# Hybrid layer: gated recurrence, differential attention and gated output projections with caches

A Trainium2 kernel in Tile, and a series of changes to it. Each change is traced through the code, then its result is given.

The kernel normalises the tokens, runs the gated recurrence channel block by channel block, computes the attention projections, runs differential attention over stream and cached sample, and merges both branches into the output. `Stage` does the large projections as a seven-product scheme: `plan_w` and `plan_x` load and combine operands, split each into a high and a low float32r part, and `pair` or `sample` multiplies them on the tensor engine into PSUM. `run` works in ticks: tasks registered with `at` are written out when their tick comes, and from tick 0 on `manual_schedule` keeps the tensor, vector, scalar and GpSimd engines in that written order. Tiles come from rings such as `c`, `f` and `va`, weights from fifteen one-slot places handed out through `wfree`; a tile waits until a slot of its tag is released. DMAs on the sync queue load operands and store results, and Tile supplies the semaphores between engines.

## The inputs

The reference program's inputs, by name, type and shape:

~~~text
x_prompt: float32 [1, 2048, 1024]
x_sample: float32 [1, 64, 1024]
cache_k: float32 [1, 1, 4096, 8, 128]
cache_v: float32 [1, 1, 4096, 8, 128]
state_conv: float32 [1, 1, 3, 1024]
state_lru: float32 [1, 1, 1024]
norm_gain: float32 [1, 1024]
w_in: float32 [1, 1024, 8192]
conv_w: float32 [1, 4, 1024]
conv_b: float32 [1, 1024]
w_rg: float32 [1, 8, 128, 128]
b_rg: float32 [1, 1024]
w_ig: float32 [1, 8, 128, 128]
b_ig: float32 [1, 1024]
lru_lambda: float32 [1, 1024]
q_norm_gain: float32 [1, 64]
k_norm_gain: float32 [1, 64]
rel_bias: float32 [32, 8]
lam_q1: float32 [1, 64]
lam_k1: float32 [1, 64]
lam_q2: float32 [1, 64]
lam_k2: float32 [1, 64]
subln_gain: float32 [1, 128]
w_proj_a: float32 [1, 1024, 1024]
w_proj_b: float32 [1, 1024, 1024]
w_out: float32 [1, 1024, 1024]
~~~

## The kernel

This version passes the check below. Parts that the changes do not touch are left out, as marked.

~~~python
import math
from contextlib import ExitStack
import numpy as np
import concourse.bass as bass
import concourse.tile as tile
from concourse import mybir
from concourse.masks import make_identity
from concourse._compat import with_exitstack
F32 = mybir.dt.float32
F32R = mybir.dt.float32r
AF = mybir.ActivationFunctionType
ALU = mybir.AluOpType
AX = mybir.AxisListType
PSUM = bass.MemoryType.PSUM
DRAM = bass.MemoryType.DRAM
P = 128
D = 1024
KT = D // P
TP = 2048
TS = 64
T = TP + TS
NH = 8
DK = 64
PAST = 4096
EPS = 1e-6
LAM_INIT = 0.8 - 0.6 * math.exp(-0.3 * 0)
NEG = -1.0e30
BATCHES = [(0, 2), (2, 4), (4, 8), (8, 11), (11, 13), (13, 17)]
GROUPS = [(0, 512), (512, 512), (1024, 384), (1408, 384), (1792, 320)]
TOK = [(t * P, min(P, T - t * P)) for t in range((T + P - 1) // P)]
NT = len(TOK)
STRIP = 384
C_W, C_B, C_BR, C_BI, C_LAM, C_H0, C_ST, C_GN = 0, 4, 5, 6, 7, 8, 9, 12
NCH = 13
SLK = 3.0
LAG = 3
NSL = {"S0": 4, "S1": 2, "T0": 4, "T1": 2}
EPSP = 0.05
RW = "tile"
ORDER = [7, 0, 6, 1, 4, 2, 5, 3]
SP0 = 2
SP1 = 3
def newton(nc, y, v, tmp, steps):
    for _ in range(steps):
        nc.vector.scalar_tensor_tensor(tmp, y, -0.5, y, op0=ALU.mult, op1=ALU.mult)
        nc.vector.tensor_tensor(tmp, tmp, v, op=ALU.mult)
        nc.vector.scalar_tensor_tensor(y, tmp, 1.5, y, op0=ALU.add, op1=ALU.mult)
def mm3(nc, out, shi, slo, mhi, mlo, start, stop, more=False):
    kw = dict(skip_group_check=True) if more else {}
    nc.tensor.matmul(out, shi, mhi, start=start, stop=False, **kw)
    nc.tensor.matmul(out, shi, mlo, start=False, stop=False, **kw)
    nc.tensor.matmul(out, slo, mhi, start=False, stop=stop, **kw)
ITEMS = [(0, 1), (2,), (3,), "s", (4,), (5,), (6, 7)]
SLOTS = 61
class Stage:
    def __init__(self, nc, tc, c, name, ident, order, bufs, first=()):
        self.nc, self.ident = nc, ident
        self.tc, self.c, self.first = tc, c, first
        pool = lambda n, b, **kw: c.enter_context(tc.tile_pool(name=n + name, bufs=b, reuse_waits=RW, **kw))
        place = lambda i: pool(f"wq{i}_", 1, side="right")
        self.wq = [place(i) for i in range(7)]
        self.xr = pool("xr", 2, side="right")
        self.xo = pool("xo", 5, side="right")
        self.wq += [place(i) for i in range(7, 15)]
        self.wfree = list(order)
        self.bufs = bufs
        self.sb = pool("sb", 1)
        self.wk = pool("wk", 1) if name == "a" else None
        self.pm = pool("pm", 4, space=PSUM)
        self.pz = pool("pz", 2, space=PSUM)
        self.pt = pool("pt", 2, space=PSUM)
        self.now = -99
        self.tasks = {}
    def at(self, s, fn):
        self.tasks.setdefault(max(s, self.now), []).append(fn)
    def tick(self):
        todo = self.tasks.setdefault(self.now, [])
        while todo:
            todo.pop(0)()
        del self.tasks[self.now]
        self.now += 1
    def small(self, tag="c", dt=F32):
        return self.sb.tile([P, 512], dt, name="s" + tag, bufs=self.bufs[tag])
    def raw(self, nm):
        tag = {"S3": "A21", "A0": "A21", "A1": "A22"}.get(nm, nm)
        return self.xr.tile([P, 4, P], F32, name="x" + tag, bufs=4 if tag == "A22" else 2)
    def wtile(self, dt=F32, pick=None):
        good = [p for p in self.wfree if pick is not None and (p in self.first) == pick]
        i = good[0] if good else self.wfree[0]
        self.wfree.remove(i)
        return i, self.wq[i].tile([P, 4, 512], dt, name="w8")
    def plan_w(self, src, ws, b, pick):
        nc, q, at = self.nc, {}, self.at
        def load(nm, i):
            q[nm] = self.wtile(pick=pick)
            for k in range(0, 4, 2):
                nc.sync.dma_start(q[nm][1][:, k : k + 2, :], src[i, :, k : k + 2, :])
        def sub(dst, x, y, over=None):
            q[dst] = q[over] if over else self.wtile(pick=pick)
            for i in range(2):
                s = slice(2 * i, 2 * i + 2)
                nc.vector.tensor_tensor(q[dst][1][:, s, :], q[x][1][:, s, :], q[y][1][:, s, :], op=ALU.subtract)
        def cut(nm):
            at_, raw = q[nm]
            soon = pick if pick is None else nm in ("B11", "T1")
            (hi_at, hi), (lo_at, lo) = self.wtile(F32R, soon), self.wtile(F32R, soon)
            for i in range(2):
                s = slice(2 * i, 2 * i + 2)
                nc.scalar.copy(hi[:, s, :], raw[:, s, :])
                eng = nc.vector if i == 0 else nc.gpsimd
                eng.tensor_tensor(lo[:, s, :], raw[:, s, :], hi.bitcast(F32)[:, s, :], op=ALU.subtract)
            ws[nm] = hi, lo, (hi_at, lo_at)
            if nm != "T2":
                self.wfree.append(at_)
# ... lines 115 to 121 left out
        at(b - 1, lambda: (sub("T3", "B22", "B12", "B12"), sub("T4", "B21", "T2", "T2")))
        for i, nm in enumerate(("B21", "T3", "B22", "T4")):
            at(b + 2 * i, lambda nm=nm: cut(nm))
    def plan_x(self, src, item, xs, s, b):
        nc, q, at = self.nc, {}, self.at
        V, G = nc.vector, nc.gpsimd
        def load(nm, t, half):
            tn = TOK[t][1]
            q[nm] = self.raw(nm)
            nc.sync.dma_start(q[nm][:, :, :tn], src[t, :, half * 4 : half * 4 + 4, :tn])
        def add(eng, dst, x, y, op, over=None):
            q[dst] = q[over] if over else self.raw(dst)
            eng.tensor_tensor(q[dst], q[x], q[y], op=op)
        def hi(nm):
            o = self.xo.tile([P, 2, 4, P], F32R, name="x8")
            xs[nm] = o[:, 0], o[:, 1]
            nc.scalar.copy(xs[nm][0], q[nm])
        def lo(nm, eng):
            eng.tensor_tensor(xs[nm][1], q[nm], xs[nm][0].bitcast(F32), op=ALU.subtract)
        if item == "s":
            def both():
                o = self.xo.tile([P, 2, 4, P], F32R, name="x8")
                for i in range(2):
                    r = q[f"A{i}"][:, :, :TS]
                    xs[f"A{i}"] = o[:, i]
                    nc.scalar.copy(o[:, i, :, :TS], r)
                    V.tensor_tensor(o[:, i, :, TS:], r, o.bitcast(F32)[:, i, :, :TS], op=ALU.subtract)
            at(b - 5, lambda: (load("A0", NT - 1, 0), load("A1", NT - 1, 1)))
            at(b - 2, both)
            return
        u, v = item, item + 8
        at(b - 9, lambda: (load("A21", v, 0), load("A22", v, 1)))
        at(b - 8, lambda: (load("A11", u, 0), load("A12", u, 1)))
        at(b - 6, lambda: add(V, "S1", "A21", "A22", ALU.add))
        at(b - 5, lambda: (add(V, "S2", "S1", "A11", ALU.subtract), add(G, "S3", "A11", "A21", ALU.subtract, "A21")))
        at(b - 4, lambda: add(G, "S4", "A12", "S2", ALU.subtract))
        off = b - s[0]
        for nm, k, eng in zip(("A11", "S1", "S2", "A12", "S3", "S4", "A22"), s, (G, G, V, V, G, G, V)):
            at(k + off - 4, lambda nm=nm: hi(nm))
            at(k + off - 3, lambda nm=nm, eng=eng: lo(nm, eng))
    def product(self, out, a, b, start, stop, more=False):
        for kt in range(4):
            mm3(self.nc, out, a[0][:, kt, :], a[1][:, kt, :], b[0][:, kt, :], b[1][:, kt, :],
                start and kt == 0, stop and kt == 3, more)
    def pair(self, item, x, w, done):
        nc, V = self.nc, self.nc.vector
        bank = lambda: self.pm.tile([P, 512], F32, name="acc")
        def prod(out, a, b, first):
            self.product(out, x[a], w[b], first, True, not first)
            if item == 7:
                self.wfree.extend(w[b][2])
        bx, p1 = bank(), self.small()
        prod(bx, "A11", "B11", True)
        nc.scalar.copy(p1, bx)
        yield
        by, p5 = bank(), self.small()
# ... lines 178 to 184 left out
        bz = self.pz.tile([P, 512], F32, name="acz")
# ... lines 186 to 198 left out
        c21 = self.small()
        nc.scalar.copy(c21, bx)
        done(item + 8, 0, c21)
        yield
    def sample(self, x, w, done):
        nc = self.nc
        def product(out, a, b, start, stop):
            for kt in range(4):
                nc.tensor.matmul(out, a[:, kt, :], b[0][:, kt, :], start=start and kt == 0, stop=stop and kt == 3,
                                 skip_group_check=True)
                nc.tensor.matmul(out[:TS], a[:, kt, :TS], b[1][:, kt, :], start=False, stop=stop and kt == 3,
                                 skip_group_check=True)
        def out(half, bank):
            c = self.small()
            nc.scalar.copy(c, bank)
            part = self.small("f")
            nc.sync.dma_start(part[:TS], c[TS:])
            self.at(self.now + 3, lambda: (nc.vector.tensor_tensor(c[:TS], c[:TS], part[:TS], op=ALU.add),
                                           done(NT - 1, half, c)))
        bank = lambda: self.pm.tile([P, 512], F32, name="acc")
        b2 = bank()
        product(b2, x["A0"], w["B11"], True, False)
        self.tick()
        b1 = bank()
        product(b1, x["A0"], w["B11"], True, False)
        self.tick()
        product(b2, x["A0"], w["T1"], False, False)
        self.tick()
        product(b1, x["A1"], w["B21"], False, True)
        out(0, b1)
        self.tick()
        product(b2, x["A1"], w["B22"], False, True)
        out(1, b2)
        self.tick()
    def run(self, groups):
        plan, b = [], 0
        for g, (wsrc, xsrc, out) in enumerate(groups):
            ws = {}
            last = g == len(groups) - 1 and self.first
            self.plan_w(wsrc, ws, b, False if last else None)
            for its in ITEMS:
                n = len(its)
                gens = []
                for k, it in enumerate(its):
                    xs = {}
                    s = [b + i for i in range(5)] if it == "s" else [b + n * i + k for i in range(7)]
                    self.plan_x(xsrc, it, xs, s, s[0] - 1 if it == 4 else s[0])
                    gens.append((it, xs, ws, out, s))
                plan.append((gens, b))
                b += 5 if its == "s" else 7 * n
        self.now = -20
        while self.now < 0:
            self.tick() if self.now in self.tasks else self.skip()
        E = mybir.EngineType
        self.c.enter_context(self.tc.manual_schedule(engines={E.PE, E.DVE, E.Activation, E.Pool}))
        for items, b in plan:
            assert self.now == b
            gens = []
            for it, xs, ws, out, s in items:
                done = out(it, s)
                if it == "s":
                    self.sample(xs, ws, done)
                else:
                    gens.append(self.pair(it, xs, ws, done))
            for _ in range(7 if gens else 0):
                for g in gens:
                    next(g)
                    self.tick()
        while self.tasks:
            self.tick() if self.now in self.tasks else self.skip()
    def skip(self):
        self.now += 1
@with_exitstack
def stream_step_kernel(ctx, tc, I, O):
    nc = tc.nc
    dram = ctx.enter_context(tc.tile_pool(name="dram", bufs=1, space=DRAM))
    qh_d = dram.tile([NH, P, T], F32, name="qh_d")
    ql_d = dram.tile([NH, P, T], F32, name="ql_d")
    kh_d = dram.tile([NH, P, T], F32, name="kh_d")
    kl_d = dram.tile([NH, P, T], F32, name="kl_d")
    zb_d = dram.tile([NT, P, D], F32, name="zb_d")
    ga_d = dram.tile([NT, P, D], F32, name="ga_d")
    gb_d = dram.tile([NT, P, D], F32, name="gb_d")
    m1_d = dram.tile([NT, P, D], F32, name="m1_d")
    strip_d = dram.tile([NH, P * STRIP], F32, name="strip_d")
    xn_d = dram.tile([NT, P, KT, P], F32, name="xn_d")
    ya_d = dram.tile([NT, P, KT, P], F32, name="ya_d")
    yb_d = dram.tile([NT, P, KT, P], F32, name="yb_d")
    mt_d = dram.tile([NT, P, KT, P], F32, name="mt_d")
    kT_d, v_d = O["kT"], O["v"]
    cst = ctx.enter_context(tc.tile_pool(name="cst", bufs=1))
    ident = cst.tile([P, P], F32, name="ident")
    make_identity(nc, ident)
    vec = cst.tile([P, 4], F32, name="vec")
    nc.sync.dma_start(vec, I["vec"])
    chan = cst.tile([P, KT, NCH], F32, name="chan")
    nc.sync.dma_start(chan, I["chan"])
    ones = cst.tile([P, 2], F32, name="ones")
    nc.vector.memset(ones, 1.0)
    far = cst.tile([P, NH], F32, name="far")
    nc.sync.dma_start(far, I["far"].to_broadcast([P, NH]))
    neglam = cst.tile([P, 1], F32, name="neglam")
    negc = cst.tile([P, KT], F32, name="negc")
    halfc = cst.tile([P, KT], F32, name="halfc")
    gq = cst.tile([P, 1], F32, name="gq")
    gs = cst.tile([P, 1], F32, name="gs")
# ... lines 305 to 307 left out
    convo = cst.tile([P, KT, 2, 3], F32, name="convo")
    lruo = cst.tile([P, KT, 2], F32, name="lruo")
# ... lines 310 to 346 left out
    with ExitStack() as c1:
# ... lines 348 to 350 left out
        for g in range(5):
            xpool[g] = c1.enter_context(tc.tile_pool(name=f"xn{g}", reuse_waits=RW, side="right", bufs=1))
        def resident(g):
            gw = GROUPS[g][1]
            both = xpool[g].tile([P, 2 * KT * gw], F32R, name=f"x{g}")
            xh[g], xl[g] = (both[:, i * KT * gw : (i + 1) * KT * gw].rearrange("p (k t) -> p k t", k=KT)
                            for i in range(2))
        for g in range(3):
            resident(g)
        came = [xpool[g].tile([P, 2 * KT * GROUPS[g][1]], F32, name=f"x{g}") for g in (3, 4)]
        wp = c1.enter_context(tc.tile_pool(name="wp", reuse_waits=RW, bufs=6))
        ha = c1.enter_context(tc.tile_pool(name="ha", reuse_waits=RW, bufs=1))
        nm = c1.enter_context(tc.tile_pool(name="nm", reuse_waits=RW, bufs=2))
        gp = c1.enter_context(tc.tile_pool(name="gpb", reuse_waits=RW, bufs=1))
        xs = {}
        wr = c1.enter_context(tc.tile_pool(name="wr", reuse_waits=RW, bufs=2))
        hk = c1.enter_context(tc.tile_pool(name="hk", reuse_waits=RW, bufs=1))
        wk = c1.enter_context(tc.tile_pool(name="wkb", reuse_waits=RW, bufs=2))
        pm = c1.enter_context(tc.tile_pool(name="pmb", reuse_waits=RW, bufs=3, space=PSUM))
        pg = c1.enter_context(tc.tile_pool(name="pgb", reuse_waits=RW, bufs=2, space=PSUM))
        pt = c1.enter_context(tc.tile_pool(name="ptb", reuse_waits=RW, bufs=3, space=PSUM))
        gain = lambda kt: chan[:, kt, C_GN : C_GN + 1]
        def load_w1(i):
            ws = []
            for kt in range(0, KT, 4):
                raw = wr.tile([P, 512], F32, name="raw")
                nc.sync.dma_start(raw, I["w1b"][i, :, kt : kt + 4, :].rearrange("p k c -> p (k c)"))
                hi = wp.tile([P, 512], F32R, name="wh")
                lo = wp.tile([P, 512], F32R, name="wl")
# ... lines 380 to 387 left out
        def tokslice(t):
            t0, tn = TOK[t]
            for g, (g0, gw) in enumerate(GROUPS):
                if g0 <= t0 < g0 + gw:
                    return g, t0 - g0, tn
        def load_x(t):
# ... lines 394 to 398 left out
            elif t < 16:
                xt = wp.tile([P, 512], F32, name="wh"), wp.tile([P, 512], F32, name="wl")
            else:
                xt = gp.tile([P, D], F32, name="xt")
# ... lines 403 to 407 left out
        def norm_batch(a, b):
            ssq = nm.tile([P, 8], F32, name="ssq")
# ... lines 410 to 412 left out
            for t in range(a, b):
                g, o, tn = tokslice(t)
                for i in range(2):
                    junk = wk.tile([P, 512], F32, name="sz")
# ... lines 417 to 420 left out
            v = nm.tile([P, 4], F32, name="v0")[:, :n]
            nc.vector.tensor_tensor(v, ssq[:, 0:n], ssq[:, 4 : 4 + n], op=ALU.add)
            nc.vector.tensor_scalar(v, v, 1.0 / D, EPS, op0=ALU.mult, op1=ALU.add)
            y = nm.tile([P, 4], F32, name="y0")[:, :n]
            tmp = nm.tile([P, 4], F32, name="tmp0")[:, :n]
# ... lines 426 to 433 left out
        def turn_x(t):
            g, o, tn = tokslice(t)
            xt = xs.pop(t)
            for half in range(2):
                ptx = pt.tile([P, 4, P], F32, name="ptx")
# ... lines 439 to 444 left out
        def keep_x(t, half):
            g, o, tn = tokslice(t)
            ks = slice(half * 4, half * 4 + 4)
            raw = wr.tile([P, 4, P], F32, name="raw")
            nc.vector.tensor_tensor(
                raw[:, :, :tn], xh[g].bitcast(F32)[:, ks, o : o + tn], xl[g].bitcast(F32)[:, ks, o : o + tn], op=ALU.add
            )
            for j in range(4):
                nc.scalar.mul(raw[:, j, :tn], raw[:, j, :tn], gain(4 * half + j))
            nc.sync.dma_start(xn_d[t, :, ks, :tn], raw[:, :, :tn])
        def mm_part(acc, w, g, a, b, mid=None):
            for kt in range(KT):
                mm3(nc, acc[:, a:b], w[kt][0], w[kt][1], xh[g][:, kt, a:b], xl[g][:, kt, a:b], kt == 0, kt == KT - 1)
                if mid and kt == 3:
                    mid()
            tick[0] += 1
            while pend and pend[0][0] <= tick[0]:
                _, fn, args = pend.pop(0)
                fn(*args)
        bank = lambda: pm.tile([P, 512], F32, name="accb")
        def mm_grp(w, g, mid=None):
            acc = bank()
            mm_part(acc, w, g, 0, GROUPS[g][1], mid)
            return acc
        tick = [0]
        pend = []
        def hawk(n, wxa, wza, nxt):
            raw = wk.tile([P, 2, P], F32, name="rawg", bufs=1)
            nc.sync.dma_start(raw, I["wgate"][n])
            ghi = wk.tile([P, 2, P], F32R, name="ghi")
            glo = wk.tile([P, 2, P], F32R, name="glo")
# ... lines 476 to 479 left out
            def take_xa(g, px):
                gw = GROUPS[g][1]
                xa = wk.tile([P, 520], F32, name="xa")
# ... lines 483 to 486 left out
                if g < 4:
                    nc.scalar.copy(xa[:, 3 : 3 + gw], px[:, :gw])
                    st["prev"] = xa[:, gw : gw + 3]
                    L = gw
                else:
# ... lines 492 to 497 left out
                    L = 324
                xc = wk.tile([P, 512], F32, name="xc")
# ... lines 500 to 504 left out
                ch = wk.tile([P, 512], F32R, name="ch")
                cl = ha.tile([P, 512], F32R, name="cl")
# ... lines 507 to 509 left out
            def take_za(g, pz, SZ, off):
                gw = GROUPS[g][1]
                sz = wk.tile([P, 512], F32, name="sz")
# ... lines 513 to 520 left out
            for half in ((0, 1), (2, 3, 4)):
                R = hk.tile([P, 1092], F32, name="R")
                IX = hk.tile([P, 1092], F32, name="IX")
                SZ = hk.tile([P, 1092], F32, name="SZ")
                A = ha.tile([P, 1092], F32, name="A")
# ... lines 526 to 547 left out
        def gates(n, ghi, glo, ch, cl, xc, R, IX, off, L):
            cw = lambda j: chan[:, n, j : j + 1]
            pr = pg.tile([P, 512], F32, name="pr")
            mm3(nc, pr[:, :L], ghi[:, 0, :], glo[:, 0, :], ch[:, :L], cl[:, :L], True, True)
            nc.scalar.activation(R[:, off : off + L], pr[:, :L], AF.Sigmoid, bias=cw(C_BR))
            pi = pg.tile([P, 512], F32, name="pr")
            mm3(nc, pi[:, :L], ghi[:, 1, :], glo[:, 1, :], ch[:, :L], cl[:, :L], True, True)
            ig = wk.tile([P, 512], F32, name="sz")
            nc.scalar.activation(ig[:, :L], pi[:, :L], AF.Sigmoid, bias=cw(C_BI))
            nc.vector.tensor_tensor(IX[:, off : off + L], ig[:, :L], xc[:, :L], op=ALU.mult)
# ... lines 558 to 594 left out
        def norm_next(k):
            while ahead[0] < len(BATCHES) and BATCHES[ahead[0]][0] < k:
                norm_batch(*BATCHES[ahead[0]])
                ahead[0] += 1
        def turn_next():
            if seen[0] == 11:
                resident(3)
            if seen[0] == 14:
                resident(4)
            norm_next(seen[0] + 3)
            if seen[0] < NT:
                turn_x(seen[0])
                if 6 <= seen[0] < 9:
                    load_x(seen[0] + 5)
                seen[0] += 1
# ... lines 610 to 621 left out
        constants(hk.tile([P, 1092], F32, name="SZ"))
        hawk(0, w0, w1, turn_next)
        assert seen[0] == NT
        kept = [(t, h) for t in range(NT) for h in range(2)]
        def next_keep():
            if kept:
                keep_x(*kept.pop(0))
        for n in range(1, KT):
            hawk(n, load_w1(2 * n), load_w1(2 * n + 1), next_keep)
# ... lines 631 to 635 left out
    with ExitStack() as c:
        S = Stage(nc, tc, c, "a", ident, [2, 3, 0, 4, 5, 1, 6, 9, 8, 10, 11, 14, 12, 13, 7], dict(c=9, f=8), (0, 1, 2))
        at, small = S.at, S.small
        def out_v(item, b):
            def done(t, half, c):
                tn = TOK[t][1]
                nc.sync.dma_start(
                    v_d[2 * half : 2 * half + 2, :tn, t, :].rearrange("b p c -> p b c"),
                    c[:tn].rearrange("p (b c) -> p b c", b=2),
                )
            return done
        def out_gate(dst, silu):
            def out(item, b):
                def done(t, half, c):
                    tn = TOK[t][1]
                    sg = small("f") if silu else c
                    to = dst[t, :tn, 512 * half : 512 * half + 512]
                    def first():
                        nc.scalar.activation(sg[:tn], c[:tn], AF.Sigmoid)
                        if not silu:
                            nc.sync.dma_start(to, sg[:tn])
                    def second():
                        nc.vector.tensor_tensor(sg[:tn], sg[:tn], c[:tn], op=ALU.mult)
                        nc.sync.dma_start(to, sg[:tn])
                    at(S.now + 1, first)
                    if silu:
                        at(S.now + 2, second)
                return done
            return out
        def out_qk(h0):
            def out(item, b):
                got = []
                def done(t, half, c):
                    tn = TOK[t][1]
                    if len(got) == 0:
                        got.append(S.wk.tile([P, 16], F32, name="va", bufs=4))
                    v = got[0]
                    i = len(got) - 1
                    got.append((half, t, c))
                    sqv = small("f")
                    at(S.now + 1, lambda: nc.scalar.activation(sqv[:tn], c[:tn], AF.Square))
                    at(S.now + 2, lambda: nc.vector.tensor_reduce(
                        v[:tn, 8 * i : 8 * i + 8], sqv[:tn].rearrange("p (g d) -> p g d", d=DK), axis=AX.X, op=ALU.add
                    ))
                    if i == 0:
                        return
                    mine = got[1:]
                    del got[:]
                    tm = max(TOK[t_][1] for _, t_, _ in mine)
                    y = []
                    def root():
                        y.append(S.wk.tile([P, 16], F32, name="ya", bufs=2))
                        nc.vector.tensor_scalar(v[:tm], v[:tm], 1.0 / DK, EPS, op0=ALU.mult, op1=ALU.add)
                        nc.scalar.activation(y[0][:tm], v[:tm], AF.Sqrt)
                    def scale():
                        tmp = S.wk.tile([P, 16], F32, name="tmpa")
                        nc.vector.reciprocal(y[0][:tm], y[0][:tm])
                        newton(nc, y[0][:tm], v[:tm], tmp[:tm], 1)
                        for i, (_, t_, c_) in enumerate(mine):
                            n_ = TOK[t_][1]
                            cv = c_[:n_].rearrange("p (g d) -> p g d", d=DK)
                            nc.vector.tensor_tensor(
                                cv, cv, y[0][:n_, 8 * i : 8 * i + 8].unsqueeze(2).to_broadcast([n_, 8, DK]), op=ALU.mult
                            )
                    at(S.now + 2, root)
                    at(S.now + 3, scale)
                    for i, m in enumerate(mine):
                        at(S.now + (6 if item != "s" else 8) + i, lambda m=m: turn_qk(h0, *m))
                return done
            return out
        def turn_qk(h0, isk, t, c):
            tn = TOK[t][1]
            ptq = S.pt.tile([P, 4, P], F32, name="ptx")
            for j in range(4):
                nc.tensor.transpose(ptq[:, j, :tn], c[:tn, j * P : (j + 1) * P], ident[:tn, :tn])
            pq = ptq[:, :, :tn]
            new = lambda: small("f").rearrange("p (h t) -> p h t", h=4)[:, :, :tn]
            s = slice(t * P, t * P + tn)
            put = lambda dst, o: nc.sync.dma_start(dst[h0 : h0 + 4, :, s].rearrange("h p t -> p h t"), o)
            hi = new()
            if isk:
                kf, lo = new(), new()
                nc.scalar.mul(kf, pq, gk)
                nc.scalar.copy(hi.bitcast(F32R), kf)
                nc.gpsimd.tensor_tensor(lo.bitcast(F32R), kf, hi, op=ALU.subtract)
                put(kT_d, kf)
            else:
                nc.scalar.mul(hi.bitcast(F32R), pq, gq)
                lo = new()
                nc.vector.scalar_tensor_tensor(lo.bitcast(F32R), pq, gq, hi, op0=ALU.mult, op1=ALU.subtract)
            put(kh_d if isk else qh_d, hi)
            put(kl_d if isk else ql_d, lo)
        def strips():
            sc = small("f")
            oh, rb = sc[:, :STRIP], sc[:, STRIP : STRIP + NH]
            nc.sync.dma_start(oh[:32], I["onehot"])
            nc.sync.dma_start(rb[:32], I["rel_bias"])
            def one(h):
                pst = S.pt.tile([P, 512], F32, name="ptx")
                nc.tensor.matmul(
                    pst[:, :STRIP], rb[:32, h : h + 1].to_broadcast([32, P]), oh[:32], start=True, stop=True
                )
                at(S.now + 1, lambda: two(h, pst))
            def two(h, pst):
                so = small()
                nc.scalar.copy(so[:, :STRIP], pst[:, :STRIP])
                nc.sync.dma_start(strip_d[h].rearrange("(p x) -> p x", p=P), so[:, :STRIP])
            for h in range(NH):
                at(18 + h, lambda h=h: one(h))
        at(12, strips)
        S.run([
            (I["wg"][0], xn_d, out_v),
            (I["wg"][1], xn_d, out_qk(0)),
# ... lines 749 to 752 left out
        ])
    with ExitStack() as c:
        c.enter_context(tc.manual_schedule(engines={mybir.EngineType.PE}))
        top = lambda name, bufs=1: c.enter_context(
            tc.tile_pool(name=name, reuse_waits=RW, side="right", bufs=bufs))
# ... lines 758 to 763 left out
        sr = c.enter_context(tc.tile_pool(name="sr", reuse_waits=RW, bufs=1))
        tp = c.enter_context(tc.tile_pool(name="tp2", reuse_waits=RW, bufs=4))
        ps = c.enter_context(tc.tile_pool(name="ps2", reuse_waits=RW, bufs=2, space=PSUM))
        pt = c.enter_context(tc.tile_pool(name="pt2", reuse_waits=RW, bufs=3, space=PSUM))
        po = c.enter_context(tc.tile_pool(name="po2", reuse_waits=RW, bufs=1, space=PSUM))
        neg = wk.tile([64, 64], F32, name="neg", bufs=1)
        nc.gpsimd.memset(neg, NEG)
        def load_k(h, u):
            K = kps[h % 2].tile([P, 2, 1024], F32R, name=f"k_{u}")
            cols = slice(u * 1024, u * 1024 + 1024)
            nc.sync.dma_start(K[0:DK].bitcast(F32), kh_d[h, :, cols].rearrange("(m d) k -> d m k", m=2))
            nc.sync.dma_start(K[DK:P].bitcast(F32), kl_d[h, :, cols].rearrange("(m d) k -> d m k", m=2))
            return K
        def load_v(h, u):
            V = kps[h % 2].tile([P, 8, P], F32, name=f"v_{u}")
            nc.sync.dma_start(V, v_d[h // 2, :, u * 8 : u * 8 + 8, (h % 2) * P : (h % 2 + 1) * P])
            return V
        def load_kv(h, u):
            return load_k(h, u), load_v(h, u)
        def load_bands(h):
            band = wk.tile([P, 256], F32, name="band")
# ... lines 785 to 790 left out
            bands = wk.tile([P, 192], F32, name="bands")
# ... lines 792 to 794 left out
        def load_q(h, p):
            Qs = []
            for nm, src in (("Q1", qh_d), ("Q2", ql_d)):
                Q = wk.tile([P, 2, 256], F32R, name=nm, bufs=3)
                sv = src[h, :, p * 256 : p * 256 + 256].rearrange("(m d) k -> d m k", m=2)
                nc.sync.dma_start(Q[0:DK].bitcast(F32), sv)
                nc.sync.dma_start(Q[DK:P].bitcast(F32), sv)
                Qs.append(Q)
            return Qs
        def score_units(h, hd, Q, i, st):
# ... lines 805 to 810 left out
            def product(m, u):
                if u == 0:
                    cx["S"].append((sp if nu == 2 else sr).tile([P, 1024 * nu], F32, name=f"{tag}{m}", bufs=NSL[f"{tag}{m}"]))
                    cx["mp"].append(wk.tile([P, 4], F32, name="mp", bufs=4))
                w = min(n - u * 1024, 1024)
                if n > 512 or m == 0:
                    cx["pk"] = ps.tile([P, 1024], F32, name="pk")
                pk = cx["pk"][:, 512 * m :] if n <= 512 else cx["pk"]
                step = 384 if w == 640 else 512
                for j, a in enumerate(range(0, w, step)):
                    wm = max(min(step, w - a), 256)
                    kk = hd[u][0][:, m, a : a + wm]
                    o = slice(512 * j, 512 * j + wm)
                    nc.tensor.matmul(pk[:, o], Q[0][:, m, qs], kk, start=True, stop=False)
                    nc.tensor.matmul(pk[:, o], Q[1][:, m, qs], kk, start=False, stop=True)
            def evacuate(m, u):
# ... lines 827 to 851 left out
                nm = wk.tile([P, 1], F32, name="nm", bufs=4)
# ... lines 853 to 856 left out
                S = cx["S"]
                cf = wk.tile([P, 1], F32, name="cf", bufs=4)
# ... lines 859 to 869 left out
        def turn_units(hd, p, ce, co, st):
            cx = {}
            def turn(kp2):
                ptt = pt.tile([P, 4, P], F32, name="ptt")
                tw = tp.tile([P, 4, P], F32, name="tw")
# ... lines 875 to 879 left out
                def pv():
                    if kp2 == 0:
                        cx["acc"] = po.tile([P, 2, P], F32, name="accv")
                    acc = cx["acc"]
                    for j, (kt, r) in enumerate(srcs):
                        nc.tensor.matmul(acc[:, r, :], tw[:, j, :], hd[kt // 8][1][:, kt % 8, :],
                                         start=kt == r == 0, stop=kt == 2 * p + 1)
                    if kp2 == p:
                        settle(st, 2 * p, acc, P)
                return pv
            return [(4 if k < p else 3, lambda k=k: turn(k)) for k in range(p + 1)]
        def settle(st, t, acc, tn):
            n = acc.shape[1]
            o = st["o"]
            nc.scalar.copy(o[:tn, t : t + n, :], acc[:tn])
            for j in range(t, t + n):
                junk = wy.tile([P, P], F32, name="sqo")
                nc.scalar.activation(junk[:tn], o[:tn, j, :], AF.Square, accum_out=st["q2"][:tn, j : j + 1])
        def sample_score_units(h, hd, st):
            cx = {}
            def prep():
                Q = wk.tile([P, P], F32, name="Qs")
                nc.gpsimd.memset(Q, 0.0)
                qs = wk.tile([P, 2, TS], F32, name="qs")
# ... lines 904 to 908 left out
                kn = wy.tile([P, TS], F32, name="kn")
# ... lines 910 to 914 left out
            def load(r):
                kc = rp.tile([P, 1024], F32, name="raw")
                nc.sync.dma_start(kc, I["ckT"][h, :, r * 1024 : (r + 1) * 1024])
                cx["kc"][r] = kc
            def unit(r):
                bands = hd["b"][1]
                if r == 0:
                    st["sa"] = sq.tile([P, 2048], F32, name="SA")
                    st["sb"] = sq.tile([P, 2112], F32, name="SB")
                    cx["mp"] = wk.tile([P, 6], F32, name="mps")
# ... lines 925 to 927 left out
                pk = ps.tile([P, 1024], F32, name="pk")
# ... lines 929 to 951 left out
                nm = wk.tile([P, 1], F32, name="nms")
                nc.vector.tensor_reduce(nm, mp, axis=AX.X, op=ALU.max, negate=True)
                ss = wk.tile([P, 2], F32, name="sss")
                nc.scalar.activation(sa, sa, AF.Exp, bias=nm, accum_out=ss[:, 0:1])
                nc.scalar.activation(sb, sb, AF.Exp, bias=nm, accum_out=ss[:, 1:2])
                cs = wk.tile([P, 1], F32, name="css")
# ... lines 958 to 962 left out
        def sample_turn_units(h, hd, st):
            cx = {"vc": {}}
            def load(r):
                vc = rp.tile([P, 8, P], F32, name="raw")
                nc.sync.dma_start(vc, I["cv"][h, :, r * 8 : r * 8 + 8, :])
                cx["vc"][r] = vc
            def turn(j8):
                if j8 == 0:
                    load(0)
                    load(1)
                    vn = wy.tile([TS, P], F32, name="vn")
# ... lines 974 to 977 left out
                ptt = pt.tile([P, 4, P], F32, name="ptt")
                tw = tp.tile([P, 4, P], F32, name="tw")
# ... lines 980 to 988 left out
                def pv():
                    if j8 == 0:
                        cx["acc"] = po.tile([P, 2, P], F32, name="accv")
# ... lines 992 to 999 left out
                    osb = wy.tile([P, P], F32, name="osb")
# ... lines 1001 to 1003 left out
            def join(osb):
                pc = pt.tile([P, 4, P], F32, name="ptt")
                nc.tensor.matmul(pc[:TS, 0, :], comb, osb, start=True, stop=True)
                settle(st, NT - 1, pc[:, 0:1, :], TS)
            return [(4 if j < 8 else 1, lambda j=j: turn(j)) for j in range(9)]
        comb = wy.tile([P, TS], F32, name="comb", bufs=1)
        nc.vector.tensor_tensor(comb, ident[:, 0:TS], ident[:, TS:P], op=ALU.add)
        def finish(h, t0, n, st):
            o = st["o"]
            s0, v = st["s0"][:, t0 : t0 + n], st["q2"][:, t0 : t0 + n]
            e2 = wk.tile([P, NT], F32, name="e2")[:, :n]
            nc.vector.scalar_tensor_tensor(e2, s0, EPS, s0, op0=ALU.mult, op1=ALU.mult)
            nc.vector.scalar_tensor_tensor(v, v, 1.0 / P, e2, op0=ALU.mult, op1=ALU.add)
            y = wk.tile([P, NT], F32, name="yo")[:, :n]
# ... lines 1018 to 1022 left out
            def weigh(b, nb):
                tn = TOK[b][1]
                zt = wk.tile([P, 4, P], F32, name="zt", bufs=3)
# ... lines 1026 to 1035 left out
            def part(b, nb):
                tn = TOK[b][1]
                pb = pt.tile([P, 4, P], F32, name="ptt")
                for j in range(nb):
                    nc.tensor.transpose(pb[:, j, :tn], o[:tn, b + j, :], ident[:tn, :tn])
                yt = wy.tile([P, 4, P], F32, name="yt")
                nc.vector.tensor_scalar(yt[:, :nb, :tn], pb[:, :nb, :tn], gs, None, op0=ALU.mult)
                nc.sync.dma_start(yb_d[b : b + nb, :, h, :tn].rearrange("b p t -> p b t"), yt[:, :nb, :tn])
# ... lines 1044 to 1055 left out
        def book(e, at, dur):
            at = max(at, pe[0] - 40.0)
            sp_ = [x for x in spans[e] if x[1] > pe[0] - 40.0]
            for a, b in sp_:
                if at + dur <= a:
                    break
                at = max(at, b)
            sp_.append((at, at + dur))
            spans[e] = sorted(sp_)
            return at + dur
        def free(name):
            n, r = rings[name]
            return r[-n][0] if len(r) >= n else 0.0
        def take(name):
            slot = [9e9]
            rings[name][1].append(slot)
            return slot
# ... lines 1073 to 1094 left out
        def open_s():
            kind, h, p, st = S_q.pop(0)
            hd = hds[h]
            if "o" not in st:
                st["o"] = wk.tile([P, NT, P], F32, name="o")
                for nm in ("q2", "s0", "s1"):
                    st[nm] = wk.tile([P, NT], F32, name=nm)
# ... lines 1102 to 1111 left out
            Q = Qt.pop((h, p))
# ... lines 1113 to 1125 left out
        def when_s():
            kind, h, st, d, fn = cur_s[0]
            t = max(pe[0], free("ps"))
            if kind == "pair":
                p, r, n, tag, cx, parts = d
                for m, u in parts:
                    if u == 0:
                        t = max(t, free(f"{tag}{m}"))
            return t
# ... lines 1135 to 1164 left out
        def open_p():
            kind, h, p, st = P_q.pop(0)
            hd = hds[h]
            us = sample_turn_units(h, hd, st) if kind == "samp" else turn_units(hd, p, st[p][0], st[p][1], st)
            for i, (k, fn) in enumerate(us):
                cur_p.append((kind, h, p, st, i, i == len(us) - 1, k, fn))
        def when_p():
            return max(pe[0], ready[cur_p[0][:3]], free("pt"), free("tw"))
# ... lines 1173 to 1183 left out
        def when_v():
            return max(pe[0], lagged[0][8], free("po") if lagged[0][4] == 0 else 0.0)
# ... lines 1186 to 1204 left out
        while S_q or P_q or cur_s or cur_p or lagged or extras:
# ... lines 1206 to 1218 left out
            go = pe[0] + EPSP
            if len(lagged) > LAG and tv <= go:
                run_v()
            elif ts <= go and (turn_s or tp_ > go):
                run_s()
                turn_s = False
# ... lines 1225 to 1232 left out
    with ExitStack() as c:
        S = Stage(nc, tc, c, "d", ident, [0, 1, 2, 9, 3, 4, 5, 6, 7, 8, 10, 11, 12, 13, 14], dict(c=8, f=6, o=3))
        at, small = S.at, S.small
        cols = lambda src, t, half: src[t, : TOK[t][1], 512 * half : 512 * half + 512]
        def fetcher(item, s, src, late=0):
            got = {}
            def load(t, half):
                got[t, half] = small("f")
                nc.sync.dma_start(got[t, half][: TOK[t][1]], src(t, half))
            if item == "s":
                want = [(s[3] + 2, NT - 1, 0), (s[4] + 2, NT - 1, 1)]
            else:
                want = [(s[3] - 1, item, 0), (s[4] - 1, item + 8, 1), (s[5] - 1, item, 1), (s[6] - 1, item + 8, 0)]
            for k, t, half in want:
                at(k + late, lambda t=t, half=half: load(t, half))
            return got
        def out_a(item, s):
            gt = fetcher(item, s, lambda t, h: cols(ga_d, t, h))
            def done(t, half, c):
                tn = TOK[t][1]
                def one():
                    nc.gpsimd.tensor_tensor(c[:tn], c[:tn], gt.pop((t, half))[:tn], op=ALU.mult)
                    nc.sync.dma_start(cols(m1_d, t, half), c[:tn])
                at(S.now + 1, one)
            return done
        def out_b(item, s):
            gt = fetcher(item, s, lambda t, h: cols(gb_d, t, h))
            mt = fetcher(item, s, lambda t, h: cols(m1_d, t, h), 1)
            def done(t, half, c):
                tn = TOK[t][1]
                at(S.now + 1, lambda: nc.gpsimd.tensor_tensor(c[:tn], c[:tn], gt.pop((t, half))[:tn], op=ALU.mult))
                at(S.now + 2, lambda: nc.vector.tensor_tensor(c[:tn], c[:tn], mt.pop((t, half))[:tn], op=ALU.add))
                def out(ptm):
                    o = small("o").rearrange("p (k t) -> p k t", k=4)
                    nc.scalar.copy(o[:, :, :tn], ptm[:, :, :tn])
                    nc.sync.dma_start(mt_d[t, :, half * 4 : half * 4 + 4, :tn], o[:, :, :tn])
                def turn():
                    ptm = S.pt.tile([P, 4, P], F32, name="ptx")
                    for j in range(4):
                        nc.tensor.transpose(ptm[:, j, :tn], c[:tn, j * P : (j + 1) * P], ident[:tn, :tn])
                    at(S.now + 1, lambda: out(ptm))
                at(S.now + 5, turn)
            return done
        def out_y(item, s):
            xt = fetcher(item, s, lambda t, h: I["x"][t * P : t * P + TOK[t][1], 512 * h : 512 * h + 512])
            def done(t, half, c):
                tn = TOK[t][1]
                def one():
                    nc.vector.tensor_tensor(c[:tn], c[:tn], xt.pop((t, half))[:tn], op=ALU.add)
                    nc.sync.dma_start(O["y"][t * P : t * P + tn, 512 * half : 512 * half + 512], c[:tn])
                at(S.now + 1, one)
            return done
# ... lines 1285 to 1289 left out
def _onehot():
    rel = np.arange(STRIP) - 255
    n = np.abs(rel)
    large = 8 + (
        np.log(np.maximum(n, 1).astype(np.float32) / np.float32(8)) / np.float32(math.log(16)) * np.float32(8)
    ).astype(np.int32)
    bucket = np.where(rel > 0, 16, 0) + np.where(n < 8, n, np.minimum(large, 15))
    return (np.arange(32)[:, None] == bucket[None, :]).astype(np.float32)
_OUTS = {
# ... lines 1299 to 1304 left out
def _layout(inputs):
# ... lines 1306 to 1324 left out
    gk2 = np.tile(a["k_norm_gain"][0], 2)
    gq2 = np.tile(a["q_norm_gain"][0], 2)
# ... lines 1327 to 1341 left out
def kernel(**inputs):
# ... lines 1343 to 1346 left out
    ins = {
        n: nc.dram_tensor("in_" + n, v.shape, mybir.dt.from_np(v.dtype), kind="ExternalInput").ap()
        for n, v in arrays.items()
    }
    outs = {n: nc.dram_tensor("out_" + n, s, F32, kind="ExternalOutput").ap() for n, s in _OUTS.items()}
# ... lines 1352 to 1366 left out
~~~

## The check

Each version is built for the chip and then run in the instruction-level simulator with its race detector on. The run must end, and the outputs must be finite and agree with the reference within bounds. A version can fail by a data race (a PSUM bank conflict among them), a semaphore race, a deadlock, NaN or inf, wrong values, a read of memory that it has not written, or a refusal by the build. The simulator fills memory that was never written with NaN and refuses most reads of bytes that still belong to an earlier tile. Tile gives a tile its slot at its first write; tiles of one tag take their slots in the order in which the code first writes them, while other ready work may be reordered; a deadlock over slots is found when the kernel is built.

## Change 1, to the kernel above

This one passes the check and is taken as given; some later changes start from it.

~~~diff
--- before.py
+++ after.py
@@ -60,12 +60,12 @@
         place = lambda i: pool(f"wq{i}_", 1, side="right")
         self.wq = [place(i) for i in range(7)]
         self.xr = pool("xr", 2, side="right")
-        self.xo = pool("xo", 5, side="right")
+        self.xo = pool("xo", 6, side="right")
         self.wq += [place(i) for i in range(7, 15)]
         self.wfree = list(order)
         self.bufs = bufs
         self.sb = pool("sb", 1)
-        self.wk = pool("wk", 1) if name == "a" else None
+        self.wk = pool("wk", 5) if "o" not in bufs else None
         self.pm = pool("pm", 4, space=PSUM)
         self.pz = pool("pz", 2, space=PSUM)
         self.pt = pool("pt", 2, space=PSUM)
@@ -213,7 +213,7 @@
             nc.scalar.copy(c, bank)
             part = self.small("f")
             nc.sync.dma_start(part[:TS], c[TS:])
-            self.at(self.now + 3, lambda: (nc.vector.tensor_tensor(c[:TS], c[:TS], part[:TS], op=ALU.add),
+            self.at(self.now + 5, lambda: (nc.vector.tensor_tensor(c[:TS], c[:TS], part[:TS], op=ALU.add),
                                            done(NT - 1, half, c)))
         bank = lambda: self.pm.tile([P, 512], F32, name="acc")
         b2 = bank()
@@ -242,7 +242,7 @@
                 for k, it in enumerate(its):
                     xs = {}
                     s = [b + i for i in range(5)] if it == "s" else [b + n * i + k for i in range(7)]
-                    self.plan_x(xsrc, it, xs, s, s[0] - 1 if it == 4 else s[0])
+                    self.plan_x(xsrc, it, xs, s, s[0] - 2 if it == 4 else s[0])
                     gens.append((it, xs, ws, out, s))
                 plan.append((gens, b))
                 b += 5 if its == "s" else 7 * n
@@ -634,7 +634,7 @@
         nc.sync.dma_start(O["conv"], convo)
         nc.sync.dma_start(O["lru"], lruo)
     with ExitStack() as c:
-        S = Stage(nc, tc, c, "a", ident, [2, 3, 0, 4, 5, 1, 6, 9, 8, 10, 11, 14, 12, 13, 7], dict(c=9, f=8), (0, 1, 2))
+        S = Stage(nc, tc, c, "a", ident, [2, 3, 0, 4, 5, 1, 6, 9, 8, 10, 11, 14, 12, 13, 7], dict(c=8, f=6), (0, 1, 2))
         at, small = S.at, S.small
         def out_v(item, b):
             def done(t, half, c):
@@ -668,7 +668,7 @@
                 def done(t, half, c):
                     tn = TOK[t][1]
                     if len(got) == 0:
-                        got.append(S.wk.tile([P, 16], F32, name="va", bufs=4))
+                        got.append(S.wk.tile([P, 16], F32, name="va"))
                     v = got[0]
                     i = len(got) - 1
                     got.append((half, t, c))
@@ -682,20 +682,20 @@
                     mine = got[1:]
                     del got[:]
                     tm = max(TOK[t_][1] for _, t_, _ in mine)
-                    y = []
+                    sr = S.wk.tile([P, 16], F32, name="sra")
+                    y = S.wk.tile([P, 16], F32, name="ya")
+                    tmp = S.wk.tile([P, 16], F32, name="tmpa")
                     def root():
-                        y.append(S.wk.tile([P, 16], F32, name="ya", bufs=2))
                         nc.vector.tensor_scalar(v[:tm], v[:tm], 1.0 / DK, EPS, op0=ALU.mult, op1=ALU.add)
-                        nc.scalar.activation(y[0][:tm], v[:tm], AF.Sqrt)
+                        nc.scalar.activation(sr[:tm], v[:tm], AF.Sqrt)
                     def scale():
-                        tmp = S.wk.tile([P, 16], F32, name="tmpa")
-                        nc.vector.reciprocal(y[0][:tm], y[0][:tm])
-                        newton(nc, y[0][:tm], v[:tm], tmp[:tm], 1)
+                        nc.vector.reciprocal(y[:tm], sr[:tm])
+                        newton(nc, y[:tm], v[:tm], tmp[:tm], 1)
                         for i, (_, t_, c_) in enumerate(mine):
                             n_ = TOK[t_][1]
                             cv = c_[:n_].rearrange("p (g d) -> p g d", d=DK)
                             nc.vector.tensor_tensor(
-                                cv, cv, y[0][:n_, 8 * i : 8 * i + 8].unsqueeze(2).to_broadcast([n_, 8, DK]), op=ALU.mult
+                                cv, cv, y[:n_, 8 * i : 8 * i + 8].unsqueeze(2).to_broadcast([n_, 8, DK]), op=ALU.mult
                             )
                     at(S.now + 2, root)
                     at(S.now + 3, scale)
@@ -1231,7 +1231,7 @@
                 pe[0] = min([ts, tp_, tv] + [e[0] for e in extras])
             assert pe[0] < 5000.0
     with ExitStack() as c:
-        S = Stage(nc, tc, c, "d", ident, [0, 1, 2, 9, 3, 4, 5, 6, 7, 8, 10, 11, 12, 13, 14], dict(c=8, f=6, o=3))
+        S = Stage(nc, tc, c, "d", ident, [0, 1, 2, 8, 3, 4, 5, 6, 7, 9, 10, 11, 12, 13, 14], dict(c=8, f=5, o=2))
         at, small = S.at, S.small
         cols = lambda src, t, half: src[t, : TOK[t][1], 512 * half : 512 * half + 512]
         def fetcher(item, s, src, late=0):
@@ -1240,9 +1240,9 @@
                 got[t, half] = small("f")
                 nc.sync.dma_start(got[t, half][: TOK[t][1]], src(t, half))
             if item == "s":
-                want = [(s[3] + 2, NT - 1, 0), (s[4] + 2, NT - 1, 1)]
+                want = [(s[4], NT - 1, 0), (s[4] + 1, NT - 1, 1)]
             else:
-                want = [(s[3] - 1, item, 0), (s[4] - 1, item + 8, 1), (s[5] - 1, item, 1), (s[6] - 1, item + 8, 0)]
+                want = [(s[3] - 2, item, 0), (s[4] - 2, item + 8, 1), (s[5] - 2, item, 1), (s[6] - 2, item + 8, 0)]
             for k, t, half in want:
                 at(k + late, lambda t=t, half=half: load(t, half))
             return got
~~~

## Change 2, on top of change 1

~~~diff
--- before.py
+++ after.py
@@ -65,7 +65,7 @@
         self.wfree = list(order)
         self.bufs = bufs
         self.sb = pool("sb", 1)
-        self.wk = pool("wk", 5) if "o" not in bufs else None
+        self.wk = pool("wk", 1) if name == "a" else None
         self.pm = pool("pm", 4, space=PSUM)
         self.pz = pool("pz", 2, space=PSUM)
         self.pt = pool("pt", 2, space=PSUM)
@@ -634,7 +634,7 @@
         nc.sync.dma_start(O["conv"], convo)
         nc.sync.dma_start(O["lru"], lruo)
     with ExitStack() as c:
-        S = Stage(nc, tc, c, "a", ident, [2, 3, 0, 4, 5, 1, 6, 9, 8, 10, 11, 14, 12, 13, 7], dict(c=8, f=6), (0, 1, 2))
+        S = Stage(nc, tc, c, "a", ident, [2, 3, 0, 4, 5, 1, 6, 9, 8, 10, 11, 14, 12, 13, 7], dict(c=8, f=7), (0, 1, 2))
         at, small = S.at, S.small
         def out_v(item, b):
             def done(t, half, c):
@@ -737,7 +737,7 @@
                 )
                 at(S.now + 1, lambda: two(h, pst))
             def two(h, pst):
-                so = small()
+                so = small("f")
                 nc.scalar.copy(so[:, :STRIP], pst[:, :STRIP])
                 nc.sync.dma_start(strip_d[h].rearrange("(p x) -> p x", p=P), so[:, :STRIP])
             for h in range(NH):
~~~

The change makes `wk` a one-slot pool for stage "a", raises `f` to seven slots there and lets `two` take `so` from `f` instead of `c`. Two things are to be checked: whether each `va` is released before another interleaved item's `va` must be written into the only slot, and whether the `f` ring can take the `so` tiles of `strips` beside its other users.

An `out_qk` closure takes `va` at its first result, writes it by `tensor_reduce` two ticks later, and last reads it in `newton` inside `scale`, three ticks after its second result. `run` alternates items 0 and 1, so the steps of one item lie two ticks apart. With item 0's first result in tick t, its second comes at t+2 or later and its `scale` at t+5 or later. Item 1's first result comes at t+1, its reduce at t+3.

`va` has no `bufs` and the pool has one slot. Item 0's `va` takes it at t+2. Item 1's reduce at t+3 needs that slot, which only item 0's `scale` frees. Both are vector instructions in fixed written order, and `scale` stands behind the reduce. Two tiles must be live and one slot exists: the reduce waits for `scale`, and `scale` waits for the reduce.

In `f`, `sc` holds one of seven slots until tick 25, and the `so` tiles of ticks 19 to 26 leave by their own DMAs, while `out_v` takes none. That ring holds; the circle over `va` remains.

Verdict: it deadlocks.

Result: the version deadlocked.

~~~text
DeadlockException: Deadlock detected!
Tile w8_7632 (needed by I-7633, InstDMACopy from kernel.py::97) is waiting for a slot of tag 'w8' (without tag= or offset=, a tile's tag is its name) of pool 'wq10_a' (bufs=1); all of that tag's slots are held by w8_6075.
Tile w8_7776 (needed by I-7777, InstDMACopy from kernel.py::97) is waiting for a slot of tag 'w8' (without tag= or offset=, a tile's tag is its name) of pool 'wq11_a' (bufs=1); all of that tag's slots are held by w8_6076.
Tile w8_7901 (needed by I-7902, InstDMACopy from kernel.py::97) is waiting for a slot of tag 'w8' (without tag= or offset=, a tile's tag is its name) of pool 'wq8_a' (bufs=1); all of that tag's slots are held by w8_6219.
[cut]
~~~

## Change 3, to the kernel above

This one passes the check and is taken as given; a later change starts from it.

~~~diff
--- before.py
+++ after.py
@@ -63,7 +63,7 @@
         self.xo = pool("xo", 5, side="right")
         self.wq += [place(i) for i in range(7, 15)]
         self.wfree = list(order)
-        self.bufs = bufs
+        self.bufs, self.alone = bufs, name == "a"
         self.sb = pool("sb", 1)
         self.wk = pool("wk", 1) if name == "a" else None
         self.pm = pool("pm", 4, space=PSUM)
@@ -107,7 +107,7 @@
             for i in range(2):
                 s = slice(2 * i, 2 * i + 2)
                 nc.scalar.copy(hi[:, s, :], raw[:, s, :])
-                eng = nc.vector if i == 0 else nc.gpsimd
+                eng = nc.vector if i == 0 or self.alone else nc.gpsimd
                 eng.tensor_tensor(lo[:, s, :], raw[:, s, :], hi.bitcast(F32)[:, s, :], op=ALU.subtract)
             ws[nm] = hi, lo, (hi_at, lo_at)
             if nm != "T2":
@@ -122,9 +122,24 @@
         at(b - 1, lambda: (sub("T3", "B22", "B12", "B12"), sub("T4", "B21", "T2", "T2")))
         for i, nm in enumerate(("B21", "T3", "B22", "T4")):
             at(b + 2 * i, lambda nm=nm: cut(nm))
-    def plan_x(self, src, item, xs, s, b):
+    def plan_x(self, src, item, xs, s, b, keep=None, kept=None):
         nc, q, at = self.nc, {}, self.at
-        V, G = nc.vector, nc.gpsimd
+        names = ("A11", "S1", "S2", "A12", "S3", "S4", "A22")
+        if kept is not None:
+            def take(k, nms):
+                o = self.xo.tile([P, 2, 4, P], F32R, name="x8")
+                for i in range(2):
+                    nc.sync.dma_start(o[:, i].bitcast(F32), kept[k, :, i])
+                if len(nms) == 1:
+                    xs[nms[0]] = o[:, 0], o[:, 1]
+                else:
+                    xs.update({nm: o[:, i] for i, nm in enumerate(nms)})
+            if item == "s":
+                at(s[0] - 4, lambda: take(56, ("A0", "A1")))
+            for j, nm in enumerate(names if item != "s" else ()):
+                at(s[j] - 4, lambda j=j, nm=nm: take(7 * item + j, (nm,)))
+            return
+        V, G = nc.vector, nc.vector if keep is not None else nc.gpsimd
         def load(nm, t, half):
             tn = TOK[t][1]
             q[nm] = self.raw(nm)
@@ -138,6 +153,9 @@
             nc.scalar.copy(xs[nm][0], q[nm])
         def lo(nm, eng):
             eng.tensor_tensor(xs[nm][1], q[nm], xs[nm][0].bitcast(F32), op=ALU.subtract)
+            if keep is not None:
+                for i in range(2):
+                    nc.sync.dma_start(keep[7 * item + names.index(nm), :, i], xs[nm][i].bitcast(F32))
         if item == "s":
             def both():
                 o = self.xo.tile([P, 2, 4, P], F32R, name="x8")
@@ -146,6 +164,8 @@
                     xs[f"A{i}"] = o[:, i]
                     nc.scalar.copy(o[:, i, :, :TS], r)
                     V.tensor_tensor(o[:, i, :, TS:], r, o.bitcast(F32)[:, i, :, :TS], op=ALU.subtract)
+                    if keep is not None:
+                        nc.sync.dma_start(keep[56, :, i], o.bitcast(F32)[:, i])
             at(b - 5, lambda: (load("A0", NT - 1, 0), load("A1", NT - 1, 1)))
             at(b - 2, both)
             return
@@ -156,7 +176,7 @@
         at(b - 5, lambda: (add(V, "S2", "S1", "A11", ALU.subtract), add(G, "S3", "A11", "A21", ALU.subtract, "A21")))
         at(b - 4, lambda: add(G, "S4", "A12", "S2", ALU.subtract))
         off = b - s[0]
-        for nm, k, eng in zip(("A11", "S1", "S2", "A12", "S3", "S4", "A22"), s, (G, G, V, V, G, G, V)):
+        for nm, k, eng in zip(names, s, (G, G, V, V, G, G, V)):
             at(k + off - 4, lambda nm=nm: hi(nm))
             at(k + off - 3, lambda nm=nm, eng=eng: lo(nm, eng))
     def product(self, out, a, b, start, stop, more=False):
@@ -230,7 +250,7 @@
         product(b2, x["A1"], w["B22"], False, True)
         out(1, b2)
         self.tick()
-    def run(self, groups):
+    def run(self, groups, keep=None):
         plan, b = [], 0
         for g, (wsrc, xsrc, out) in enumerate(groups):
             ws = {}
@@ -242,7 +262,8 @@
                 for k, it in enumerate(its):
                     xs = {}
                     s = [b + i for i in range(5)] if it == "s" else [b + n * i + k for i in range(7)]
-                    self.plan_x(xsrc, it, xs, s, s[0] - 1 if it == 4 else s[0])
+                    self.plan_x(xsrc, it, xs, s, s[0] - 1 if it == 4 else s[0],
+                                keep if g == 0 else None, keep if g > 0 else None)
                     gens.append((it, xs, ws, out, s))
                 plan.append((gens, b))
                 b += 5 if its == "s" else 7 * n
@@ -282,6 +303,7 @@
     m1_d = dram.tile([NT, P, D], F32, name="m1_d")
     strip_d = dram.tile([NH, P * STRIP], F32, name="strip_d")
     xn_d = dram.tile([NT, P, KT, P], F32, name="xn_d")
+    xc_d = dram.tile([57, P, 2, 4, P], F32, name="xc_d")
     ya_d = dram.tile([NT, P, KT, P], F32, name="ya_d")
     yb_d = dram.tile([NT, P, KT, P], F32, name="yb_d")
     mt_d = dram.tile([NT, P, KT, P], F32, name="mt_d")
~~~

## Change 4, on top of change 1

~~~diff
--- before.py
+++ after.py
@@ -712,19 +712,25 @@
             new = lambda: small("f").rearrange("p (h t) -> p h t", h=4)[:, :, :tn]
             s = slice(t * P, t * P + tn)
             put = lambda dst, o: nc.sync.dma_start(dst[h0 : h0 + 4, :, s].rearrange("h p t -> p h t"), o)
-            hi = new()
-            if isk:
-                kf, lo = new(), new()
-                nc.scalar.mul(kf, pq, gk)
-                nc.scalar.copy(hi.bitcast(F32R), kf)
+            def first():
+                hi = new()
+                if isk:
+                    kf = new()
+                    nc.scalar.mul(kf, pq, gk)
+                    nc.scalar.copy(hi.bitcast(F32R), kf)
+                    put(kT_d, kf)
+                    at(S.now + 1, lambda: rest(kf, hi))
+                else:
+                    nc.scalar.mul(hi.bitcast(F32R), pq, gq)
+                    lo = new()
+                    nc.vector.scalar_tensor_tensor(lo.bitcast(F32R), pq, gq, hi, op0=ALU.mult, op1=ALU.subtract)
+                    put(ql_d, lo)
+                put(kh_d if isk else qh_d, hi)
+            def rest(kf, hi):
+                lo = new()
                 nc.gpsimd.tensor_tensor(lo.bitcast(F32R), kf, hi, op=ALU.subtract)
-                put(kT_d, kf)
-            else:
-                nc.scalar.mul(hi.bitcast(F32R), pq, gq)
-                lo = new()
-                nc.vector.scalar_tensor_tensor(lo.bitcast(F32R), pq, gq, hi, op0=ALU.mult, op1=ALU.subtract)
-            put(kh_d if isk else qh_d, hi)
-            put(kl_d if isk else ql_d, lo)
+                put(kl_d, lo)
+            at(S.now + 1, first)
         def strips():
             sc = small("f")
             oh, rb = sc[:, :STRIP], sc[:, STRIP : STRIP + NH]
@@ -737,7 +743,7 @@
                 )
                 at(S.now + 1, lambda: two(h, pst))
             def two(h, pst):
-                so = small()
+                so = small("f")
                 nc.scalar.copy(so[:, :STRIP], pst[:, :STRIP])
                 nc.sync.dma_start(strip_d[h].rearrange("(p x) -> p x", p=P), so[:, :STRIP])
             for h in range(NH):
~~~

The change postpones the evacuation in `turn_qk` by a tick through `first`, postpones the key's `lo` by another through `rest`, and takes `so` from `f`. Two things are to be checked: whether six `f` slots let `rest` run while `kf` and `hi` stay live across ticks, and whether two `ptx` slots suffice when interleaved items transpose before an earlier `first` has read its `ptq`.

Let s0 be the sample's first tick in an `out_qk` group. Item 3's results fall at s0-4 to s0-1, with halves 0, 1, 1, 0 as `want` in `fetcher` lists them, so its turns stand at s0+3 to s0+6, the keys at s0+4 and s0+5. `part` tiles enter `f` at s0+3 and s0+4; the vector additions that free them stand at s0+8 and s0+9.

The keys' `first` calls write `kf` and `hi` at s0+5 and s0+6. In tick s0+5 the second key's turn, queued at s0-1, runs before the first key's `first`, so at s0+6 its `first` precedes `rest`. When `rest` needs `lo`, 2 + 2 + 2 slots are held. The first `kf`, `hi` wait for this `lo`, the second for the next `rest` behind it on GpSimd. The `part` tiles wait for s0+8, but the last query's vector `lo` at s0+7 stands in front and follows the blocked tile in the ring. The circle is closed.

Two `ptx` slots hold: a transpose that waits needs only a `first` reading transposes already written.

Verdict: it deadlocks.

Result: the version deadlocked.

~~~text
DeadlockException: Deadlock detected!
Tile w8_7629 (needed by I-7630, InstDMACopy from kernel.py::97) is waiting for a slot of tag 'w8' (without tag= or offset=, a tile's tag is its name) of pool 'wq10_a' (bufs=1); all of that tag's slots are held by w8_6075.
Tile w8_7764 (needed by I-7765, InstDMACopy from kernel.py::97) is waiting for a slot of tag 'w8' (without tag= or offset=, a tile's tag is its name) of pool 'wq11_a' (bufs=1); all of that tag's slots are held by w8_6076.
Tile w8_7901 (needed by I-7902, InstDMACopy from kernel.py::97) is waiting for a slot of tag 'w8' (without tag= or offset=, a tile's tag is its name) of pool 'wq8_a' (bufs=1); all of that tag's slots are held by w8_6219.
[cut]
~~~

## Change 5, to the kernel above

~~~diff
--- before.py
+++ after.py
@@ -634,7 +634,7 @@
         nc.sync.dma_start(O["conv"], convo)
         nc.sync.dma_start(O["lru"], lruo)
     with ExitStack() as c:
-        S = Stage(nc, tc, c, "a", ident, [2, 3, 0, 4, 5, 1, 6, 9, 8, 10, 11, 14, 12, 13, 7], dict(c=9, f=8), (0, 1, 2))
+        S = Stage(nc, tc, c, "a", ident, [2, 3, 0, 4, 5, 1, 6, 9, 8, 10, 11, 14, 12, 13, 7], dict(c=8, f=6), (0, 1, 2))
         at, small = S.at, S.small
         def out_v(item, b):
             def done(t, half, c):
@@ -668,7 +668,7 @@
                 def done(t, half, c):
                     tn = TOK[t][1]
                     if len(got) == 0:
-                        got.append(S.wk.tile([P, 16], F32, name="va", bufs=4))
+                        got.append(S.wk.tile([P, 16], F32, name="va"))
                     v = got[0]
                     i = len(got) - 1
                     got.append((half, t, c))
~~~

The change reduces stage "a" to eight `c` and six `f` slots and drops `bufs=4` from `va`, which then takes the default of pool `wk`. Two things are to be checked: whether every `va` is released by its `scale` before another item's `va` must be written, and whether the smaller `c` and `f` rings cover all tiles live until `turn_qk` has used them.

Pool `wk` is built by `pool("wk", 1)`, so `va` without its own `bufs` has one slot. Its first write is the `tensor_reduce` two ticks after an item's first result; its last reader is `newton` in `scale`, three ticks after the second result. Items 0 and 1 take turns tick by tick, so an item's steps are two ticks apart. Let item 0's first result fall in tick t. It writes `va` at t+2 and runs `scale` at t+5 or later, its second result coming at t+2 or later. Item 1's first result falls in t+1, its reduce in t+3.

At t+3 the slot belongs to item 0 and is freed only by `scale`. The vector engine follows the written order, in which that `scale` comes after item 1's reduce. Reduce waits for slot, slot for `scale`, `scale` for reduce.

In `f`, the `sqv` tiles of t+1 to t+3 take at most three of six slots. The `c` tiles are rescaled by `scale` and transposed six ticks or more after the second result, all behind the stuck reduce, so neither ring can open the circle.

Verdict: it deadlocks.

Result: the version deadlocked.

~~~text
DeadlockException: Deadlock detected!
Tile w8_7617 (needed by I-7618, InstDMACopy from kernel.py::97) is waiting for a slot of tag 'w8' (without tag= or offset=, a tile's tag is its name) of pool 'wq10_a' (bufs=1); all of that tag's slots are held by w8_6075.
Tile w8_7763 (needed by I-7764, InstDMACopy from kernel.py::97) is waiting for a slot of tag 'w8' (without tag= or offset=, a tile's tag is its name) of pool 'wq11_a' (bufs=1); all of that tag's slots are held by w8_6076.
Tile w8_7882 (needed by I-7883, InstDMACopy from kernel.py::97) is waiting for a slot of tag 'w8' (without tag= or offset=, a tile's tag is its name) of pool 'wq8_a' (bufs=1); all of that tag's slots are held by w8_6219.
[cut]
~~~

## Change 6, on top of change 3

~~~diff
--- before.py
+++ after.py
@@ -262,8 +262,7 @@
                 for k, it in enumerate(its):
                     xs = {}
                     s = [b + i for i in range(5)] if it == "s" else [b + n * i + k for i in range(7)]
-                    self.plan_x(xsrc, it, xs, s, s[0] - 1 if it == 4 else s[0],
-                                keep if g == 0 else None, keep if g > 0 else None)
+                    self.plan_x(xsrc, it, xs, s, s[0] - 1 if it == 4 else s[0])
                     gens.append((it, xs, ws, out, s))
                 plan.append((gens, b))
                 b += 5 if its == "s" else 7 * n
@@ -739,7 +738,7 @@
                 kf, lo = new(), new()
                 nc.scalar.mul(kf, pq, gk)
                 nc.scalar.copy(hi.bitcast(F32R), kf)
-                nc.gpsimd.tensor_tensor(lo.bitcast(F32R), kf, hi, op=ALU.subtract)
+                nc.vector.tensor_tensor(lo.bitcast(F32R), kf, hi, op=ALU.subtract)
                 put(kT_d, kf)
             else:
                 nc.scalar.mul(hi.bitcast(F32R), pq, gq)
@@ -772,7 +771,7 @@
             (I["wg"][2], xn_d, out_qk(4)),
             (I["wg"][4], xn_d, out_gate(ga_d, False)),
             (I["wg"][5], xn_d, out_gate(gb_d, False)),
-        ])
+        ], xc_d)
     with ExitStack() as c:
         c.enter_context(tc.manual_schedule(engines={mybir.EngineType.PE}))
         top = lambda name, bufs=1: c.enter_context(
~~~

The change stops `run` from passing `keep` and `kept` to `plan_x`, passes `xc_d` to `S.run` in stage "a", and moves the key's `lo` subtraction in `turn_qk` to the vector engine. Two things are to be checked: whether no group reads `xc_d` without a prior write, and whether the vector engine's fixed order lets that `lo` obtain its `f` slot without a circular wait.

`S.run` now receives `xc_d`, but inside `run` the name `keep` has no reader left: `plan_x` is called with five arguments. Its `keep` and `kept` are None, so `take` is never registered, no store into `keep` is written, and every group loads and splits its operands through `load`, `hi` and `lo`, or `load` and `both` for the sample. `xc_d` has neither writer nor reader.

In `turn_qk` the scalar engine writes `kf` and `hi`, and the vector engine then writes `lo`. A blocked `lo` would block every vector instruction behind it, so what counts is the `f` tiles freed only behind it. Let s0 be the sample's first tick: `part` is written at s0+3 and s0+4 and freed by additions at s0+6 and s0+7, and item 3's key turns stand at s0+4 and s0+5. Two `part` tiles, `kf`, `hi` and `lo` make five of eight. For interleaved items, one `sqv` awaiting its reduce replaces the `part` tiles: four. Earlier outputs leave by DMA, and a later turn's tiles come after this `lo` in the ring. Its inputs come from scalar instructions written before it, so `lo` gets its slot.

Verdict: it passes the check.

Result: the version passed the check.
